# A change to a kernel

A Trainium2 kernel in raw Bass. Each change is traced through the code before it is run; then its result is given, and at the end why.

## The inputs

From the reference program:

~~~python
D_MODEL = 1024
BATCH = 1
SEQ = 256
DEPTH = 2
N_MIXERS = 2
N_HEADS = 16
HEAD_DIM = D_MODEL // N_HEADS
MOBA_BLOCK = 256
MOBA_TOPK = 3
Q_CHUNK = 32
ROPE_THETA = 10000.0
CONV_WIDTH = 3
D_FF = 2816
RMS_EPS = 1e-6
NEG_INF = -1e30
N_CONV_LAYERS = (DEPTH + 1) // 2
N_ATTN_LAYERS = DEPTH // 2
POOL_WINDOWS = (2, 4, 8, 16)
POOL_GROUP = D_MODEL // 8
POOL_WIDTH = POOL_GROUP * len(POOL_WINDOWS)
SSM_D_INNER = D_MODEL
SSM_HEAD_DIM = 64
SSM_HEADS = SSM_D_INNER // SSM_HEAD_DIM
SSM_GROUPS = 2
SSM_STATE = 128
SSM_CONV = 4
SSM_CHUNK = 128
SSM_CONV_DIM = SSM_D_INNER + 2 * SSM_GROUPS * SSM_STATE
EVEN_IN = POOL_WIDTH + SSM_D_INNER + SSM_CONV_DIM + SSM_HEADS
EVEN_MIX = POOL_WIDTH + SSM_D_INNER
FOX_HEADS = 8
FOX_HEAD_DIM = 64
FOX_WIDTH = FOX_HEADS * FOX_HEAD_DIM
MLA_HEADS = 8
MLA_NOPE = 64
MLA_ROPE = 32
MLA_V = 64
MLA_Q_RANK = 512
MLA_KV_RANK = 256
ODD_IN = 3 * FOX_WIDTH + FOX_HEADS + MLA_Q_RANK + MLA_KV_RANK + MLA_ROPE
ATTN_BLOCK = 128
LN_EPS = 1e-5
def setup_inputs(seed=0):
    out = dict(first_inputs(seed))
    for name, value in second_inputs(seed + 1).items():
        if name != "x":
            out[name + "_2"] = value
    return out
def setup_inputs(seed=0):
    import zlib
    import numpy as np
    out = dict(_drawn_inputs(seed))
    spreads = {}
    factors = {'ffn_norm': 3.149,
     'pool_scale_2': 3.271,
     'conv_b_2': 8.0,
     'q_norm_w_2': 8.0,
     'kv_norm_w_2': 8.0,
     'fgate_b_2': 36.136}
    for name, (base, spread) in spreads.items():
        noise = np.random.default_rng([zlib.crc32(name.encode()), seed]).standard_normal(out[name].shape)
        drawn = base * np.exp(spread * noise) if base else spread * noise
        out[name] = __import__('jax').numpy.asarray(drawn.astype(out[name].dtype))
    for name, factor in factors.items():
        out[name] = (out[name] * factor).astype(out[name].dtype)
    return out
~~~

## The kernel

This version passes the check below. Parts that the changes do not touch are left out, as marked.

~~~python
import itertools
from contextlib import ExitStack
import numpy as np
import concourse.bass as bass
from concourse import mybir
F32 = mybir.dt.float32
F32R = mybir.dt.float32r
ACT = mybir.ActivationFunctionType
ALU = mybir.AluOpType
AX_X = mybir.AxisListType.X
D, S, FF = 1024, 256, 2816
CW = 2048
NRAW, NHI, NLO = 4, 5, 4
NEG = -1.0e30
def weight_plan():
# ... lines 16 to 21 left out
    def head(stage, name, layer, cols):
        for k in (0, 4):
            plan.append((f"head_{stage}", "T", name, layer, cols, 512, 4, k))
    def ffn(q, up_g, up_u, g0, u0, down, layer):
        head(f"ffn{q}", (up_g, up_u), layer, [(g0, 256), (u0, 256)])
# ... lines 27 to 36 left out
    for half in range(2):
        for part in range(3):
            t("qkv"[part] + str(half), "moba_w_qkv", 0, 1024 * part + 512 * half, 512, 8, 4)
    t("moba_out", "moba_w_o", 0, 0, 1024, 8, 2)
    ffn(1, "ffn_w_up", "ffn_w_up", 0, FF, "ffn_w_down", 1)
    for k in (0, 4):
        plan.append(("z0", "T", "even_w_in_2", 0, [(512, 496), (3072, 16)], 512, 4, k))
# ... lines 44 to 47 left out
    t("z1", "even_w_in_2", 0, 1008, 264, 8, 4)
    t("z2", "even_w_in_2", 0, 1272, 264, 8, 4)
    t("even_out", "even_w_out_2", 0, 0, 1024, 12, 2)
# ... lines 51 to 82 left out
NVEC = _n
CST = {}
_n = 0
for _name, _cols in (("uo", 256), ("gt", 128), ("mask", 256), ("rope", 128), ("rope2", 64), ("cnt", 64),
                     ("ident", 128), ("gain", 8)):
    CST[_name] = _n
    _n += _cols
NCST = _n
def constants(gain):
    c = np.zeros((128, NCST), np.float32)
    i = np.arange(128)
    c[:, CST["gain"]:CST["gain"] + 8] = gain.reshape(8, 128).T
    c[:, CST["ident"]:CST["ident"] + 128] = np.eye(128, dtype=np.float32)
    c[:, CST["uo"]:CST["uo"] + 128] = (i[:, None] <= i[None, :])
    c[:, CST["uo"] + 128:CST["uo"] + 256] = 1.0
    c[:, CST["gt"]:CST["gt"] + 128] = (i[:, None] > i[None, :])
    m = np.where(i[None, :] > i[:, None], np.float32(NEG), np.float32(0))
    c[:, CST["mask"]:CST["mask"] + 256] = np.concatenate([m, np.zeros_like(m)], 1)
    for name, half in (("rope", 32), ("rope2", 16)):
        inv = np.power(np.float32(10000.0), -np.arange(half, dtype=np.float32) / np.float32(half),
                       dtype=np.float32)
        ang = np.arange(S, dtype=np.float32)[:, None] * inv[None, :]
        t = np.stack([np.cos(ang).reshape(2, 128, half), np.sin(ang).reshape(2, 128, half)], 1)
        c[:, CST[name]:CST[name] + 4 * half] = t.transpose(2, 0, 1, 3).reshape(128, 4 * half)
    for g in range(4):
        w = 2 << g
        c[:, CST["cnt"] + 16 * g:CST["cnt"] + 16 * g + 16] = (
            np.float32(1.0) / np.minimum(np.arange(16) + 1, w).astype(np.float32))
    return c
ALIGN = 512
WARM_START, WARM_BETWEEN = 25, 0
ALPHA = float((2 * 2) ** 0.25)
RMS_EPS, LN_EPS = 1e-6, 1e-5
MOBA = """
@q0 head rope0.1.0
@k0 t0.0 t0.1 t1.0 t1.1 t2.0 t2.1 +h +h t3.0 +l t3.1 t4.0 t4.1 t5.0 t5.1 rope0.1.1 t6.0 +l rope0.0.0 t6.1 t7.0
t7.1
@v0 cross0.1.0 t0.0 t0.1 t1.0 t1.1 cross0.1.1 t2.0 t2.1 t3.0 t3.1 t4.0 rope0.0.1 t4.1 cross0.0.0 +l +h t5.0 t5.1
t6.0 t6.1 cross0.0.1 t7.0 t7.1 s0 +h n0 n1
@q1 t0.0 +l t0.1 t1.0 t1.1 vcopy0 t2.0 u0 s2 t2.1 t3.0 t3.1 u1 t4.0 n2 n3 t4.1 +l u2 t5.0 s4 t5.1 u3
t6.0 t6.1 n4 n5 +l t7.0 +h t7.1 p3 u4 +h
@k1 t0.0 t0.1 s6 t1.0 rope1.1.0 n6 rope1.1.1 t1.1 u5 t2.0 t2.1 +l t3.0 +h t3.1 n7 t4.0 u6 t4.1 t5.0
t5.1 t6.0 t6.1 t7.0 cross1.1.0 rope1.0.0 t7.1
@v1 t0.0 rope1.0.1 +h +l t0.1 u7 t1.0 +l t1.1 t2.0 cross1.1.1 t2.1 t3.0 t3.1 cross1.0.0 t4.0 cross1.0.1 t4.1
t5.0 s8 n8 t5.1 n9 t6.0 p7 t6.1 +h u8 s10 vcopy1 t7.0 +h t7.1 n10 u9 s12
@moba_out +l n11 n12 t0.0 t0.1 t1.0 u10 t1.1 u11 +h n13 t2.0 p11 u12 s14 +l u13 t2.1 n14 n15
# ... lines 129 to 144 stand in the diff
@ckv t0.0 t0.1 t1.0 t1.1 t2.0 t2.1 lrms0 t3.0 t3.1 t4.0 t4.1 +h t5.0 +l +h +l t5.1 t6.0 t6.1 forget t7.0 t7.1 latent0
lrms1 +l +h fcrows f0.0 fsoft latent1 f0.1 f1.0 f1.1 fcum +l
@vf t0.0 kcopy0 t0.1 qcopy0 latent2 t1.0 t1.1 +h t2.0 s16 s17 t2.1 t3.0 t3.1 n16 s18 s19 krope t4.0 n17 u16 t4.1
vfcopy t5.0 t5.1 t6.0 t6.1 +l u17 n18 +h t7.0 +l t7.1 n19 f2.0 u18 f2.1 +h +h +l qcopy1 u19 f3.0 f3.1
@uq kcopy1 t0.0 t1.0 s20 +l p19 +h s21 s22 n20 n21 n22 t2.0 t3.0 queries0 t0.1 u20 t1.1 t2.1 +h t3.1 queries1 u21 +h
@ukv s23 t0.0 +l u22 t1.0 p21 across0.0 kvs0 t0.1 across0.1 +l t1.1
@odd_out kvs1 n23 across0.2 t0.0 u23 t0.1 across0.3 t1.0 across1.0 t1.1 +h +l across1.1 s24 s25 across1.3 t2.0
across1.2 +l n24 s26 n25 p23 n26 u24 +h t2.1 u25 s27 rows7 n27 t3.0 p25 u26 s28 s29 n28 u27 s30 s31 e4 n29 n30 n31 p27
u28 +l t3.1 u29 g4 u30 p29 u31 g5 e5 p31 +h e6 e7 g6 end
"""
def mixed_steps(text, f_stage, b):
    steps, stage = [], None
    for word in text.split():
        name = word.rstrip("0123456789.")
        numbers = tuple(int(x) for x in word[len(name):].split(".") if x)
        if word[0] == "@":
            stage = word[1:]
        elif word == "+":
            steps.append(("pump",))
        elif word in ("+h", "+l"):
            steps.append(({"+h": "pump_hi", "+l": "pump_lo"}[word],))
        elif word == "head":
            steps += head_steps(stage, b - 1)
        elif word == "headturn":
            steps.append(("headturn", stage, 1))
        elif word == "end":
            steps += [s for s in end_steps(stage, b) if s not in steps]
        elif name == "t":
            steps.append(("t", stage) + numbers)
        elif name in ("e", "g"):
            steps.append(("part", stage, 0, "eg".index(name)) + numbers)
        elif name == "f":
            steps.append(("f", f_stage) + numbers)
        else:
            steps.append((name,) + numbers)
    return steps
def end_steps(stage, b):
    kts = range(KTS[stage] - LAST[stage] * PER[stage], KTS[stage])
    out = []
    for t, j in ((0, 0), (0, 1), (1, 0)):
        out += [("part", stage, t, j, kt) for kt in kts] + [("add", b, t, j)]
        if (t, j) == (0, 1):
            out += [("stats", b, 0)] + normed_steps(b, 0, 0) + normed_steps(b, 0, 1)
    for n, kt in enumerate(kts):
        out.append(("part", stage, 1, 1, kt))
# ... lines 190 to 200 left out
def head_steps(h, b):
# ... lines 202 to 209 left out
    elif h == "z0":
# ... lines 211 to 218 left out
    elif h == "z0":
# ... lines 220 to 266 left out
def releases(s):
    if s[0] == "t":
        _, stage, kt, t = s
# ... lines 270 to 272 left out
    if s[0] == "part":
        _, stage, t, j, kt = s
# ... lines 275 to 277 left out
ENDED = {s[1] for s in STEPS if s[0] == "part"}
F_AT = {(s[1], s[2]): n + 1 for n, s in enumerate(
    x for x in STEPS if x[0] == "f" and x[3] == (0 if PLAN[f_chunk(x[1], x[2])][5] == 128 else 1))}
EVEN_RING = [s[0] + ".".join(map(str, s[1:] or (0,))) for s in STEPS if s[0] in (
    "mix", "ends", "btok", "cb", "xtok", "decay", "state", "ysum", "yoff", "yt")]
# ... lines 283 to 288 left out
def valued_at(head):
    return 1 + sum(last < head for last in VALUED)
def t_end(stage):
    return T_AT["t", stage, KTS[stage] - 1, 1]
END_STAGE = {1: "sc_out", 2: "down0", 3: "moba_out", 4: "down1", 5: "even_out", 6: "down2", 7: "odd_out", 8: "down3"}
class Seq:
    def __init__(self, eng, sem):
        self.eng, self.sem, self.n, self.past = eng, sem, 0, {}
    def wait_ge(self, sem, value):
        if self.past.get(sem.name, 0) < value:
            self.past[sem.name] = value
            self.eng.wait_ge(sem, value)
    def own(self, instruction):
        instruction.then_inc(self.sem, 1)
        self.n += 1
# ... lines 304 to 308 left out
    def take(self, shape, dt=F32):
        n = 4
        for d in shape[1:]:
            n *= d
        t = self.nc.alloc_sbuf_tensor_at(f"t{next(self.names)}", shape, dt, offset=self.at)
        self.at += (n + 31) // 32 * 32
        assert self.at <= self.limit, (self.at, self.limit)
        return t
# ... lines 317 to 319 left out
def program(nc, ctx, wts, vec, cst, rows, small, pw, x_in, out):
    sem = lambda name: ctx.enter_context(nc.semaphore(name))
# ... lines 322 to 339 left out
    sm = fixed.take([128, 56])
    st = fixed.take([128, 64])
    mhalf = fixed.take([128, 2])
    mix_base = (fixed.at + ALIGN - 1) // ALIGN * ALIGN
    ps = ctx.enter_context(nc.psum_tensor("ps", [128, 8, 512], F32))
    ident = cs[:, CST["ident"]:CST["ident"] + 128]
    UO = cs[:, CST["uo"]:CST["uo"] + 256]
    U = cs[:, CST["uo"]:CST["uo"] + 128]
    GT = cs[:, CST["gt"]:CST["gt"] + 128]
    GAIN = cs[:, CST["gain"]:CST["gain"] + 8]
    MASK = cs[:, CST["mask"]:CST["mask"] + 256]
    ROPE = cs[:, CST["rope"]:CST["rope"] + 128].rearrange("p (t c d) -> p t c d", t=2, c=2)
    ROPE2 = cs[:, CST["rope2"]:CST["rope2"] + 64].rearrange("p (t c d) -> p t c d", t=2, c=2)
    def vcol(name, i):
        return vecs[:, VEC[name] + i:VEC[name] + i + 1]
    def half_of(j):
        return slice(j * 512, (j + 1) * 512)
    def tok(t):
        return slice(t * 128, (t + 1) * 128)
    def pair(t_, m):
        return t_[:, 2 * m:2 * m + 2, :].rearrange("p k s -> p (k s)")
    area = area_at(mix_base)
    Mh, Ml = area.take([128, 8, S], F32R), area.take([128, 8, S], F32R)
    cS, cv = (area.take([128, 2, 512]) for _ in range(2))
    cy_at = area.at
    cy, prod = (area.take([128, 2, 512]) for _ in range(2))
    XF = area_at(cy_at).take([128, 8, S])
    area = area_at(mix_base)
    HTh, HTl = area.take([128, 22, S], F32R), area.take([128, 22, S], F32R)
    yg, yu, sg = (area.take([128, 2, 512]) for _ in range(3))
    area = area_at(mix_base)
    qT, kT, vp = area.take([128, 8, S]), area.take([128, 8, S]), area.take([128, 2, 1024])
    rot = area_at(brow_at)
    rot_tmp = [rot.take([128, 8, 32]) for _ in range(2)]
    Ah, Al = area.take([128, 4, S], F32R), area.take([128, 4, S], F32R)
    moba_mem = (area.take([128, 4, 384]), area.take([128, 4, 384]), area.take([128, 4, 8]))
    area = area_at(mix_base)
    zS = XN
    xb = area.take([128, 12, S])
    Ph = area.take([128, 4, S], F32R)
    us = area_at(area.at).take([128, 4, S])
    Pl = area.take([128, 4, S], F32R)
    xtok, xdt = (area.take([128, 2, D]) for _ in range(2))
    prev = area.take([128, D])
    Btok, CBm = area.take([128, 256]), area.take([128, 4, 128])
    uda, ex = area.take([128, 2, 4, 128], F32R), area.take([128, 2, 4, 128])
# ... lines 386 to 392 stand in the diff
    xdec = area_at(grow_at).take([128, D])
    sums = [area_at(brow_at + 1024 * i).take([128, S]) for i in range(4)]
    yo = area.take([128, 2, 256])
    area = area_at(mix_base)
    odd_q = area_at(area.at)
    CQh, CQl = area.take([128, 4, S], F32R), area.take([128, 4, S], F32R)
    CKh, CKl = area.take([128, 2, S], F32R), area.take([128, 2, S], F32R)
    early = area_at(area.at)
    km = area.take([128, 2, 768])
    fc, fc2 = early.take([8, S]), early.take([8, S])
    vm, vf = area.take([128, 2, 512]), area.take([128, 2, 512])
    qh, kh = area.take([66, 8, S]), area.take([66, 8, S])
    odd_mem = (area.take([128, 4, 384]), area.take([128, 4, 384]), area.take([128, 4, 8]))
    lf = area.take([128, 16])
    f_soft = [area.take([128, 16]) for _ in range(5)]
    turned_at = area_at(xt_at)
    qmT, kmT = turned_at.take([96, 8, S]), turned_at.take([96, 8, S])
    Mo_h, Mo_l = odd_q.take([128, 4, S], F32R), odd_q.take([128, 4, S], F32R)
    Oh, Ol = area_at(grow_at).take([128, 4, S], F32R), area_at(brow_at).take([128, 4, S], F32R)
    cqkv = [[XN[:, t, 0:512] for t in range(2)], [XN[:, t, 512:768] for t in range(2)]]
    qm = [XN[:, t, 0:768] for t in range(2)]
    odd_tmp = [XN[:, 0, 768 + 128 * i:896 + 128 * i].rearrange("p (h d) -> p h d", d=16) for i in range(2)]
    krt, kr2 = (XN[:, 1, 768 + 64 * i:832 + 64 * i].rearrange("p (t d) -> p t d", d=32) for i in range(2))
    s_rawread = sem("s_first_half_read")
    s_x = [sem("s_x0_loaded"), sem("s_x1_loaded")]
    s_id, s_in, s_row = sem("s_identity_loaded"), sem("s_constants_loaded"), sem("s_rows_loaded")
    s_vec, s_first, s_full = sem("s_vectors_loaded"), sem("s_first_half_chunk_loaded"), sem("s_first_x_copied")
    s_zeros = sem("s_zeros_made")
    s_raw = [sem(f"s_weights{i}_loaded") for i in range(NRAW)]
    s_hi, s_lo = sem("s_weights_hi"), sem("s_weights_lo")
    s_f, s_t = sem("s_f_chunk_done"), sem("s_t_chunk_done")
    s_half = sem("s_half_made")
    s_add, s_sq, s_stats, s_pow = sem("s_residual"), sem("s_squared"), sem("s_stats"), sem("s_rsqrt")
    s_normb = sem("s_first_normed_behind")
    s_norm, s_turn, s_xh, s_xl = sem("s_normed"), sem("s_turned"), sem("s_x_hi"), sem("s_x_lo")
    s_out = sem("s_stored")
    s_sc_c, s_sc_v, s_sc_tap = sem("s_sc_c"), sem("s_sc_cv"), sem("s_sc_tap")
    s_sc_p, s_sc_h, s_sc_l = sem("s_sc_product"), sem("s_sc_hi"), sem("s_sc_lo")
    s_sc_half, s_sc_wide = sem("s_sc_low_half_copied"), sem("s_sc_wide_summed")
    s_tap, s_cv, s_silu = sem("s_ffn_tap"), sem("s_ffn_conv"), sem("s_ffn_silu")
    s_wide, s_half_out = sem("s_ffn_wide_summed"), sem("s_ffn_wide_half_copied")
    s_headc, s_headt = sem("s_head_copied"), sem("s_head_turned")
    s_pr, s_hh, s_hl = sem("s_ffn_product"), sem("s_ffn_hi"), sem("s_ffn_lo")
    s_rope, s_cross = sem("s_roped"), sem("s_qk_turned")
    s_crossed, s_vc = sem("s_qk_copied"), sem("s_v_copied")
    s_score, s_nmax, s_exp, s_pnorm = sem("s_scores"), sem("s_maxima"), sem("s_exps"), sem("s_probs")
# ... lines 439 to 443 left out
    s_ah, s_dready, s_psum = sem("s_a"), sem("s_decay_logs"), sem("s_pool_summed")
    s_pdiff, s_mix, s_ph, s_pl = sem("s_pool_diff"), sem("s_pool_mixed"), sem("s_pool_hi"), sem("s_pool_lo")
    s_endm, s_ends, s_btm, s_bt = sem("s_end_sums"), sem("s_end_decays"), sem("s_b_turned"), sem("s_b_copied")
    s_cbm, s_cb, s_spread = sem("s_cb"), sem("s_cb_masked"), sem("s_logs_spread")
    s_after = sem("s_after_copied")
    s_decm, s_dec, s_made = sem("s_seg_sums"), sem("s_seg_exps"), sem("s_l_made")
# ... lines 450 to 468 left out
    def used(i):
# ... lines 470 to 474 left out
        if stage in ENDED and kt >= KTS[stage] - LAST[stage] * PER[stage]:
            return s_t, T_AT["part", stage, 1, 1, kt]
# ... lines 477 to 536 left out
    T_BANK = {"head_ffn0": 0, "head_ffn1": 0, "head_ffn2": 0, "head_ffn3": 0, "z0": 0, "q0": 0, "k0": 2, "v0": 0, "q1": 2, "k1": 0, "v1": 2, "cq": 2, "ckv": 0, "vf": 0}
    def t_bank(stage, t, j):
        if stage in ("z1", "z2"):
            return 3 * t if stage == "z1" else 1 + t
        return T_BANK[stage] + t if stage in T_BANK else 2 * t + j
    def t_cols(stage):
        if stage == "uq":
            return [(0, 384), (384, 768)]
        if stage in T_BANK or stage in ("z1", "z2"):
            return [(0, {"ckv": 296, "z1": 264, "z2": 264}.get(stage, 512))]
        return [(0, 512), (512, 1024)]
    def t_bank_free(stage, t, j):
# ... lines 549 to 553 left out
        if stage[:4] == "head":
# ... lines 555 to 557 left out
        return {"v0": lambda: (s_rope, ROPE_AT["rope", 0, 1, t]),
# ... lines 559 to 562 left out
                "z0": lambda: acc_free(4, 0, t),
                "z1": lambda: ((s_xcv, 6), (s_xcv, 5))[t],
                "z2": lambda: (s_us, t + 1),
                "even_out": lambda: (s_zs, (3, 5, 6, 4)[2 * t + j]),
# ... lines 567 to 588 left out
    def t_in(stage, kt, lo):
# ... lines 590 to 595 left out
        if stage == "even_out":
# ... lines 597 to 602 left out
    def t_ready(stage, kt):
# ... lines 604 to 609 left out
        if stage == "even_out":
# ... lines 611 to 614 left out
    def t_norm(stage):
        if stage[:4] == "head":
            return f_ready(stage[5:])
        return {"z0": 4, "z1": 4, "z2": 4, "cq": 6, "ckv": 6, "vf": 6}.get(stage, 2)
# ... lines 619 to 629 left out
    def even_bank_free(name):
# ... lines 631 to 634 left out
        kind = was.rstrip("0123456789.")
        k = [int(v) for v in was[len(kind):].split(".")]
        return {"mix": lambda: (s_pl, k[0] + 1), "ends": lambda: (s_ends, 1),
                "btok": lambda: (s_bt, 1), "cb": lambda: (s_cb, 1),
# ... lines 639 to 678 left out
    def spread_over(ap, n=64):
        return ap.unsqueeze(2).to_broadcast([128, ap.shape[1], n])
    def rows_of(t, j):
        return X[:, t, half_of(j)]
    def pe_program():
# ... lines 684 to 744 left out
        def t_part(step, stage, kt, t, js, passes=(0, 1, 2)):
# ... lines 746 to 752 left out
            one_tile = stage[:4] == "head" or stage in ("q0", "z0", "cq")
# ... lines 754 to 757 left out
            for part in passes:
                a, w = ((hi, H), (hi, L), (lo, H))[part]
                if one_tile and part == 2:
                    pe.wait_ge(s_xl, xl_at(t_norm(stage), t, kt // 4))
                for j in js:
                    if kt == 0 and part == 0:
                        pe.wait_ge(*t_bank_free(stage, t, j))
                    c0, c1 = cols[j]
                    ins = mm(ps[:, t_bank(stage, t, j), 0:c1 - c0], a, w[:, k, c0:c1],
                             start=kt == 0 and part == 0, stop=kt == KTS[stage] - 1 and part == 2)
# ... lines 768 to 826 left out
            for n, h in enumerate(range(first, last, 2)):
                for kt, q, p in ((0, slice(0, 256), slice(0, 256)), (1, slice(128, 256), slice(256, 384))):
                    for i in (h, h + 1):
                        ins = mm(ps[64 * (i % 2):64 * (i % 2) + 64, 7, n * S + q.start:n * S + q.stop],
                                 value_of(a, i, kt), PT[:, i % 4, p], start=kt == 0, stop=kt == 1)
            ins.then_inc(s_pv, 1)
        def cross(s, half, is_q, i0):
            pe.wait_ge(*six_free(s))
            pe.wait_ge(s_rope, max(ROPE_AT["rope", half, is_q, t] for t in range(2)))
            for i in range(2):
                for t in range(2):
                    c0 = 512 * (1 - is_q) + (2 * i0 + i) * 128
                    ins = turn(ps[:, 6, i * S + t * 128:i * S + (t + 1) * 128], XN[:, t, c0:c0 + 128], ident)
            ins.then_inc(s_cross, 1)
        def even_step(name, *k):
            ring = name + ".".join(map(str, k or (0,)))
            bank = even_bank(ring)
            pe.wait_ge(*even_bank_free(ring))
            if name == "mix":
                g = k[0]
                pe.wait_ge(s_pw, 16)
                pe.wait_ge(s_pdiff, g + 1)
                mm(ps[:, bank, 0:S], pwt[:, g, :], sums[2 * (g % 2) + (g + 1) % 2][:], start=True,
                   stop=True).then_inc(s_mix, 1)
            elif name == "ends":
                pe.wait_ge(s_dready, 1)
                mm(ps[:, bank, 0:16], GT, da[:, 0:16], start=True, stop=True)
                mm(ps[:, bank, 16:32], U, da[:, 16:32], start=True, stop=True).then_inc(s_endm, 1)
            elif name == "btok":
                pe.wait_ge(s_xs, 1)
                for g in range(2):
                    ins = turn(ps[:, bank, tok(g)], xb[:, 8 + g, 0:128], ident)
                ins.then_inc(s_btm, 1)
            elif name == "cb":
                pe.wait_ge(s_xs, 2)
                for i in range(4):
                    c, g = i // 2, i % 2
                    ins = mm(ps[:, bank, tok(i)], xb[:, 8 + g, tok(c)], xb[:, 10 + g, tok(c)], start=True, stop=True)
                ins.then_inc(s_cbm, 1)
            elif name == "xtok":
                g, t = k
                pe.wait_ge(s_xs, XBC.index(2 * g + 1) + 1)
                for i in range(4):
                    ins = turn(ps[:, bank, tok(i)], xb[:, 4 * g + i, tok(t)], ident)
                ins.then_inc(s_xtm, 1)
# ... lines 872 to 879 stand in the diff
            elif name == "state":
                g = k[0]
                pe.wait_ge(s_xdec, g + 1)
                pe.wait_ge(s_bt, 1)
                mm(ps[:, bank, :], Btok[:, tok(g)], xdec[:, half_of(g)], start=True, stop=True).then_inc(s_stm, 1)
            elif name == "ysum":
                n = k[0]
                g, c, q = n // 4, n // 2 % 2, n % 2
                pe.wait_ge(s_made, n + 1)
                pe.wait_ge(s_xdt, 2 * g + c + 1)
                for i in range(4):
                    h = 8 * g + 4 * q + i
                    ins = mm(ps[:, bank, i * 64:(i + 1) * 64], ex[:, n % 2, i, :], xdt[:, c, h * 64:(h + 1) * 64],
                             start=True, stop=True)
                ins.then_inc(s_ym, 1)
            elif name == "yoff":
                n = k[0]
                g, h0 = n // 4, 8 * (n // 4) + 4 * (n % 2)
                pe.wait_ge(s_prev, g + 1)
                mm(ps[:, bank, 0:256], xb[:, 10 + g, 128:256], prev[:, h0 * 64:(h0 + 4) * 64], start=True,
                   stop=True).then_inc(s_yom, 1)
            elif name == "yt":
                pe.wait_ge(s_gn, 2)
                for i in range(2):
                    for t in range(2):
                        ins = turn(ps[:, bank, i * S + t * 128:i * S + (t + 1) * 128],
                                   xtok[:, t, tok(2 * k[0] + i)], ident)
                ins.then_inc(s_ytm, 1)
        def latent(k):
            bank = (7, 4, 5)[k]
            pe.wait_ge(*((s_xl, xl_at(6, 1, 1)), (s_xl, xl_at(6, 0, 0)), (s_xl, xl_at(6, 0, 1)))[k])
            pe.wait_ge(s_lrms, 2 if k < 2 else 4)
            for i in range(2):
                for t in range(2):
                    ins = turn(ps[:, bank, i * S + t * 128:i * S + (t + 1) * 128],
                               cqkv[k // 2][t][:, tok(2 * (k % 2) + i)], ident)
            ins.then_inc(s_latm, 1)
        def forget_sums():
            pe.wait_ge(s_lf, 1)
            pe.wait_ge(s_xl, xl_at(6, 1, 0))
            mm(ps[0:8, 6, 0:S], lf[:, 0:8], UO, start=True, stop=False)
            mm(ps[0:8, 6, 128:S], lf[:, 8:16], U, start=False, stop=True).then_inc(s_fcm, 1)
        def across(s, a, i):
            pe.wait_ge(*six_free(s))
            if a == 0:
# ... lines 925 to 935 left out
        for s in STEPS:
# ... lines 937 to 950 left out
            elif kind == "part":
# ... lines 952 to 958 left out
            elif kind == "warmup":
                pe.wait_ge(s_zeros, 1)
                for _ in range(k[0]):
# ... lines 962 to 970 left out
            elif kind in ("mix", "ends", "btok", "cb", "xtok", "decay", "state", "ysum", "yoff", "yt"):
# ... lines 972 to 978 left out
    def act_program():
# ... lines 980 to 1037 left out
        def exps(a, h):
            H, (Pb, _, sc), k = 16 * a + h, ATT_MEM[a], h % 4
# ... lines 1040 to 1073 left out
        def even_step(name, *k):
# ... lines 1075 to 1089 left out
            elif name == "dtsoft":
                e, u, _, _, l = dt_soft
                softplus(0, e, u, l)
                activation(ah[:], sm[:, 16:32], ACT.Exp).then_inc(s_ah, 1)
# ... lines 1094 to 1097 left out
            elif name == "ends":
                act.wait_ge(s_dready, 1)
# ... lines 1100 to 1103 left out
            elif name == "btok":
# ... lines 1105 to 1110 left out
            elif name == "decay":
                n = k[0]
                act.wait_ge(s_decm, n + 1)
# ... lines 1114 to 1119 left out
            elif name == "zsilu":
                half, t = k
                c0, n = ((0, 496), (496, 264), (760, 264))[half]
                act.wait_ge(s_t, T_AT["lo", "z0", 7, 0] if half == t == 0 else t_end(f"z{half}"))
# ... lines 1124 to 1126 left out
            elif name == "gate":
# ... lines 1128 to 1133 left out
        def odd_step(name, *k):
# ... lines 1135 to 1148 left out
            elif name == "fsoft":
                e, u, _, _, l = f_soft
# ... lines 1151 to 1277 left out
    def dve_program():
        tt, ts, stt = nc.vector.tensor_tensor, nc.vector.tensor_scalar, nc.vector.scalar_tensor_tensor
        nxt = [NLO]
        def lo(i):
# ... lines 1282 to 1287 left out
            tt(wl[:, k, 0:w], wraw[:, r, 0:w], wh[:, h, 0:w].bitcast(F32), ALU.subtract).then_inc(s_lo, 1)
        def first_lo():
            sl = slice(CW // 2, CW)
            dve.wait_ge(s_hi, 1)
            tt(wl[:, 0, sl], wraw[:, 0, sl], wh[:, 0, sl].bitcast(F32), ALU.subtract).then_inc(s_lo, 1)
# ... lines 1293 to 1297 left out
        def added(b, t, j):
            xs, c = rows_of(t, j), st[:, 4 * t + j:4 * t + j + 1]
            stage = END_STAGE[b]
            dve.wait_ge(s_t, T_AT["part", stage, t, j, KTS[stage] - 1])
            if b >= 5:
                o = st[:, 16 * t + 6 * j:16 * t + 6 * j + 6]
                rs = XN[:, t, half_of(j)]
                stt(out=rs, in0=xs, scalar=ALPHA, in1=acc(t, j), op0=ALU.mult, op1=ALU.add).then_inc(s_add, 1)
                dve.wait_ge(s_add, 4 * (b - 1) + 2 * t + j + 1)
                dve.own(nc.vector.bn_stats(out=o, in_=rs))
                return
            tt(xs, acc(t, j), xs, ALU.add).then_inc(s_add, 1)
            if j == 0:
                dve.wait_ge(s_sq, 4 * b + 2 * t + 1)
                dve.own(ts(c, c, 1.0 / D, RMS_EPS, ALU.mult, ALU.add))
        def stats(b, t):
            if b < 5:
# ... lines 1315 to 1317 left out
                stt(out=c[1], in0=c[1], scalar=1.0 / D, in1=c[0], op0=ALU.mult, op1=ALU.add).then_inc(s_stats, 1)
                return
            dve.settle()
            dve.own(nc.vector.bn_aggr(out=st[:, 16 * t + 12:16 * t + 14], in_=st[:, 16 * t:16 * t + 12]))
# ... lines 1322 to 1324 left out
        def normed(b, t, j):
# ... lines 1326 to 1328 left out
            if b < 5:
                dve.wait_ge(s_pow, 2 * b + t + 1)
                stt(out=xs if b == 4 else rs, in0=xs, scalar=st[:, 4 * t + 1:4 * t + 2], in1=grow[:, sl],
# ... lines 1332 to 1336 left out
            stt(out=xs, in0=xs, scalar=sq, in1=brow[:, sl], op0=ALU.mult, op1=ALU.add).then_inc(s_norm, 1)
        def centred(b, t, j):
# ... lines 1339 to 1341 left out
            dve.own(stt(out=X[:, t, sl], in0=XN[:, t, sl], scalar=st[:, 16 * t + 12:16 * t + 13], in1=grow[:, sl],
                        op0=ALU.subtract, op1=ALU.mult))
        def other_taps(dst, src, name, col, stride, taps, tapped, done):
            for n in range(1, taps):
                for blk in range(2):
# ... lines 1347 to 1350 left out
                    ins = stt(out=o, in0=src[:, blk * S:(blk + 1) * S - n],
# ... lines 1352 to 1354 left out
                    else:
                        dve.own(ins)
        def split(parts, hi_sem, hi_at, done):
            dve.wait_ge(hi_sem, hi_at)
            for src, hi, lo_, scale in parts:
                if scale is None:
                    ins = tt(lo_, src, hi.bitcast(F32), ALU.subtract)
                else:
                    ins = stt(out=lo_, in0=src, scalar=scale, in1=hi.bitcast(F32), op0=ALU.mult, op1=ALU.subtract)
# ... lines 1364 to 1393 left out
        def maxima(a, h):
            H, (Pb, _, sc), k, bank = 16 * a + h, ATT_MEM[a], h % 4, 4 + h % 2
# ... lines 1396 to 1404 left out
        def normalise(a, h):
            H, (Pb, _, sc), k = 16 * a + h, ATT_MEM[a], h % 4
            dve.wait_ge(s_exp, H + 1)
            dve.own(nc.vector.reciprocal(sc[:, k, 6:8], sc[:, k, 4:6]))
# ... lines 1409 to 1411 left out
        def rope_half(src, dst, heads, half, tab, t, tmp, done):
            x1, x2 = src[:, :, 0:half], src[:, :, half:2 * half]
            o1, o2 = dst[:, :, 0:half], dst[:, :, half:2 * half]
            cos = tab[:, t, 0, :].unsqueeze(1).to_broadcast([128, heads, half])
            sin = tab[:, t, 1, :].unsqueeze(1).to_broadcast([128, heads, half])
            t1, t2 = tmp[0][:, 0:heads, :], tmp[1][:, 0:heads, :]
            tt(t1, x2, sin, ALU.mult)
            tt(o1, x1, cos, ALU.mult)
            tt(t2, x1, sin, ALU.mult)
            dve.own(tt(o2, x2, cos, ALU.mult))
            dve.settle()
            tt(o1, o1, t1, ALU.subtract)
            ins = tt(o2, o2, t2, ALU.add)
            if done is None:
                dve.own(ins)
            else:
                ins.then_inc(done, 1)
        def softplus(call, x, bufs):
            e, u, d, z, l = bufs
            dve.own(ts(e[:], x, -1.0, None, ALU.mult))
            dve.settle()
            tt(e[:], e[:], x, ALU.min).then_inc(s_soft_v, 1)
            dve.wait_ge(s_soft_a, 2 * call + 1)
            ts(u[:], e[:], 1.0, None, ALU.add).then_inc(s_soft_v, 1)
            dve.wait_ge(s_soft_v, 2 * call + 2)
            dve.own(ts(d[:], u[:], -1.0, None, ALU.add))
            dve.settle()
            dve.own(ts(z[:], d[:], 0.0, None, ALU.is_equal))
            dve.settle()
            dve.own(tt(d[:], d[:], z[:], ALU.add))
            dve.settle()
            dve.own(nc.vector.reciprocal(d[:], d[:]))
            dve.settle()
            dve.own(tt(d[:], d[:], e[:], ALU.mult))
            dve.wait_ge(s_soft_a, 2 * call + 2)
            dve.own(tt(l[:], l[:], z[:], ALU.add))
            dve.settle()
            dve.own(tt(l[:], l[:], d[:], ALU.mult))
        def rms(t, dst, src, n, col, squared_, stats_, powed, done, at):
            c = st[:, col:col + 1]
            dve.wait_ge(squared_, at)
            ts(c, c, 1.0 / n, RMS_EPS, ALU.mult, ALU.add).then_inc(stats_, 1)
            dve.wait_ge(powed, at)
            ts(dst, src, c, None, ALU.mult).then_inc(done, 1)
        def even_step(name, *k):
            ring = name + ".".join(map(str, k or (0,)))
            bank = even_bank(ring) if ring in EVEN_RING else None
            two = lambda ap: ap.unsqueeze(1).to_broadcast([128, 2, 16])
            v3 = lambda t_: t_[:].rearrange("p (t e) -> p t e", t=2)
            if name == "xconv":
                m = XBC[k[0]]
                other_taps(pair(xb, m), ps[:, f_bank("even", 1 + k[0]), :], "conv_w_2", 2 * m, 12, 4,
                           (s_xtap, 2 * k[0] + 2), s_xcv)
            elif name == "dtin":
                t = k[0]
                dve.wait_ge(s_t, t_end("z0") if t else T_AT["lo", "z0", 7, 0])
                tt(da[:, 16 * t:16 * t + 16], ps[:, t_bank("z0", t, 0), 496:512], sm[:, 0:16], ALU.add).then_inc(s_dtadd, 1)
            elif name == "dtsoft":
                dve.wait_ge(s_dtadd, 2)
                softplus(0, da[:], dt_soft)
                dve.own(ts(dt_[:], da[:], 0.0, None, ALU.max))
                dve.settle()
# ... lines 1474 to 1484 stand in the diff
                dve.wait_ge(s_psum, g + 1)
                stt(out=dst[:, 16:S], in0=src[:, 16:S], scalar=1.0 / (2 << g), in1=us[:, g, 16:S], op0=ALU.mult,
                    op1=ALU.subtract).then_inc(s_pdiff, 1)
            elif name == "mix":
                g = k[0]
                split([(ps[:, bank, 0:S], Ph[:, g, :], Pl[:, g, :], vcol("pool_scale_2", g))], s_ph, g + 1, s_pl)
            elif name == "cb":
                dve.wait_ge(s_cbm, 1)
                tt(CBm[:], ps[:, bank, :].rearrange("p (i l) -> p i l", i=4),
                   U.unsqueeze(1).to_broadcast([128, 4, 128]), ALU.mult).then_inc(s_cb, 1)
            elif name == "xtok":
                g, t = k
                dve.wait_ge(s_xtok, 2 * g + t + 1)
                dve.wait_ge(s_dready, 1)
                tt(by(xdt[:, t, half_of(g)]), by(xtok[:, t, half_of(g)]),
                   spread_over(dt_[:, 16 * t + 8 * g:16 * t + 8 * g + 8]), ALU.mult).then_inc(s_xdt, 1)
            elif name == "decay":
                n = k[0]
                dve.wait_ge(s_dec, n + 1)
                dve.wait_ge(s_cb, 1)
                tt(ex[:, n % 2], ex[:, n % 2],
                   CBm[:, 2 * (n // 2 % 2) + n // 4, :].unsqueeze(1).to_broadcast([128, 4, 128]),
                   ALU.mult).then_inc(s_made, 1)
            elif name == "ysum":
                n = k[0]
                g, c, q = n // 4, n // 2 % 2, n % 2
                sl = slice((8 * g + 4 * q) * 64, (8 * g + 4 * q + 4) * 64)
                dve.wait_ge(s_ym, n + 1)
                dve.wait_ge(s_xd, 2 * g + c + 1)
                tt(xtok[:, c, sl], ps[:, bank, 0:256], xtok[:, c, sl], ALU.add).then_inc(s_ysum, 1)
            elif name == "yoff":
                n = k[0]
                h0, i = 8 * (n // 4) + 4 * (n % 2), YOFF.index(n) + 1
                sl = slice(h0 * 64, (h0 + 4) * 64)
                dve.wait_ge(s_yom, i)
                dve.wait_ge(s_ysum, n + 1)
                dve.wait_ge(s_ends, 1)
                if i > 2:
                    dve.wait_ge(s_yadd, i - 2)
                tt(by(yo[:, i % 2, :]), by(ps[:, bank, 0:256]), spread_over(E1[:, h0:h0 + 4]),
                   ALU.mult).then_inc(s_yoff, 1)
                dve.wait_ge(s_yoff, i)
                tt(xtok[:, 1, sl], xtok[:, 1, sl], yo[:, i % 2, :], ALU.add).then_inc(s_yadd, 1)
            elif name == "gate":
                dve.wait_ge(s_zs, 6)
# ... lines 1530 to 1538 left out
        def odd_step(name, *k):
# ... lines 1540 to 1549 left out
            elif name == "forget":
                dve.wait_ge(s_t, t_end("ckv"))
                tt(lf[:].rearrange("p (t c) -> p t c", t=2), ps[:, 0:2, 288:296],
                   sm[:, 48:56].unsqueeze(1).to_broadcast([128, 2, 8]), ALU.add).then_inc(s_fin, 1)
                nc.vector.tensor_copy(krt, ps[:, 0:2, 256:288]).then_inc(s_fin, 1)
            elif name == "fsoft":
                dve.wait_ge(s_fin, 1)
                softplus(1, lf[:], f_soft)
                dve.own(ts(lf[:], lf[:], 0.0, None, ALU.min))
                dve.settle()
                tt(lf[:], lf[:], f_soft[4][:], ALU.subtract).then_inc(s_lf, 1)
# ... lines 1561 to 1574 left out
            elif name == "krope":
# ... lines 1576 to 1578 left out
                for t in range(2):
                    rope_half(krt[:, t:t + 1, :], kr2[:, t:t + 1, :], 1, 16, ROPE2, t, odd_tmp, None)
                    dve.settle()
                    nc.vector.tensor_copy(km[:, t, :].rearrange("p (h d) -> p h d", d=96)[:, :, 64:96],
                                          kr2[:, t, :].unsqueeze(1).to_broadcast([128, 8, 32])).then_inc(s_kv, 1)
        nc.vector.memset(Mh[:, 0, :].bitcast(F32), 0.0).then_inc(s_zeros, 1)
        nc.vector.memset(mhalf[:], -0.5).then_inc(s_half, 1)
        for s in STEPS:
# ... lines 1587 to 1595 left out
            elif kind == "square":
# ... lines 1597 to 1600 left out
                dve.own(nc.vector.tensor_tensor_reduce(
# ... lines 1602 to 1604 left out
                dve.own(ts(c[0], c[0], 1.0 / D, RMS_EPS, ALU.mult, ALU.add))
                dve.settle()
                stt(out=c[1], in0=c[1], scalar=1.0 / D, in1=c[0], op0=ALU.mult, op1=ALU.add).then_inc(s_stats, 1)
# ... lines 1608 to 1619 left out
            elif kind == "rest":
# ... lines 1621 to 1623 left out
                tt(xt_of(XTl, t, j), x, xt_of(XTh, t, j).bitcast(F32), ALU.subtract).then_inc(s_xl, 1)
# ... lines 1625 to 1630 left out
            elif kind == "full":
                t, j = k
                dve.wait_ge(s_turn, turned_at(0, t, j))
                tt(XF[:, 4 * j:4 * j + 4, tok(t)], turned(t, j), GAIN[:, 4 * j:4 * j + 4].unsqueeze(2).to_broadcast([128, 4, 128]),
# ... lines 1635 to 1688 left out
    def pool_program():
        tt, copy, memset = nc.gpsimd.tensor_tensor, nc.gpsimd.tensor_copy, nc.gpsimd.memset
# ... lines 1691 to 1694 left out
        def rsqrt(c, done):
            pool.wait_ge(s_half, 1)
            tt(c, c, mhalf[:, 0:1], ALU.pow).then_inc(done, 1)
        def pool_sums(g):
            bufs = sums[2 * (g % 2):2 * (g % 2) + 2]
            src = us[:, g, :]
            pool.wait_ge(s_us, g // 2 + 1)
            pool.wait_ge(s_in, 32)
            if g >= 2:
                pool.wait_ge(s_mix, g - 1)
            for i in range(g + 1):
                sh, dst = 1 << i, bufs[i % 2]
                if i:
                    pool.settle()
                copy(dst[:, 0:sh], src[:, 0:sh])
                pool.own(tt(dst[:, sh:S], src[:, sh:S], src[:, 0:S - sh], ALU.add))
                src = dst
            cnt = cs[:, CST["cnt"] + 16 * g:CST["cnt"] + 16 * g + 16]
            dst = bufs[(g + 1) % 2]
            pool.settle()
            pool.own(tt(dst[:, 0:16], src[:, 0:16], cnt, ALU.mult))
            pool.settle()
            tt(dst[:, 0:16], dst[:, 0:16], us[:, g, 0:16], ALU.subtract).then_inc(s_psum, 1)
        def fill(dst, value, done):
            memset(dst, value).then_inc(done, 1)
        for s in STEPS:
            kind, k = s[0], s[1:]
            if kind == "rows":
                b = k[0]
                pool.wait_ge(s_norm, normed_at(b - 1, 1, 1))
                if b == 1:
                    pool.wait_ge(s_sc_l, 2)
                elif b == 5:
                    pool.wait_ge(s_stm, 2)
                    pool.wait_ge(s_mix, 4)
                elif b == 7:
                    pool.wait_ge(s_t, T_AT["t", "odd_out", 3, 1])
                load_rows(b)
            elif kind == "square":
                pool.wait_ge(s_stats, k[0] + 1)
                rsqrt(st[:, 4 * k[0] + 1:4 * k[0] + 2], s_pow)
            elif kind == "stats":
                b, t = k
                pool.wait_ge(s_stats, 2 * b + t + 1)
                c = 4 * t + 1 if b < 5 else 16 * t + 13
# ... lines 1740 to 1755 stand in the diff
                    pool.wait_ge(s_ends, 1)
                    pool.wait_ge(s_xdt, 2 * g + 1)
                    tt(by(xdec[:, half_of(g)]), by(xdt[:, 0, half_of(g)]), spread_over(D0[:, 8 * g:8 * g + 8]),
                       ALU.mult).then_inc(s_xdec, 1)
                pool.wait_ge(s_xdt, 2 * g + t + 1)
                xc = by(xtok[:, t, half_of(g)])
                tt(xc, xc, spread_over(sm[:, 32 + 8 * g:40 + 8 * g]), ALU.mult).then_inc(s_xd, 1)
            elif kind == "gate":
                for t in range(2):
                    pool.wait_ge(s_gst, t + 1)
                    rsqrt(st[:, t:t + 1], s_gpow)
            elif kind == "lrms":
                for t in range(2):
                    c = 40 + 2 * k[0] + t
                    pool.wait_ge(s_lst, 2 * k[0] + t + 1)
                    rsqrt(st[:, c:c + 1], s_lpow)
            elif kind == "fills":
                pool.wait_ge(*x_ready(6, 7))
                fill(qh[64:66], 1.0, s_fill)
                pool.wait_ge(s_fill, 1)
                fill(kh[64:66], 1.0, s_fill)
                pool.wait_ge(s_fill, 2)
    def sp_program():
        dma = nc.sync.dma_start
        nxt = [2 * NRAW]
        def load(i):
            if i >= len(PLAN):
                return
            w, k = PLAN[i][5] * PLAN[i][6], i % NRAW
            if i >= NRAW:
                sp.wait_ge(s_hi, split_at(i - NRAW))
                sp.wait_ge(s_lo, split_at(i - NRAW))
            if i == NRAW:
                sp.wait_ge(s_rawread, 2)
            dma(wraw[:, k, 0:w], wts[i, :, 0:w]).then_inc(s_raw[k], 16)
        dma(X[:, 0, :], x_in[0, tok(0), :]).then_inc(s_x[0], 16)
        dma(X[:, 1, :], x_in[0, tok(1), :]).then_inc(s_x[1], 16)
        first = slice(CST["ident"], NCST)
        dma(cs[:, first], cst[:, first]).then_inc(s_id, 16)
        for half, done in ((0, s_first), (1, s_raw[0])):
            cols = slice(half * CW // 2, (half + 1) * CW // 2)
            dma(wraw[:, 0, cols], wts[0, :, cols]).then_inc(done, 16)
        load(1)
        dma(vecs[:], vec).then_inc(s_vec, 16)
        for i in range(2, NRAW):
# ... lines 1801 to 1803 left out
        for s in STEPS:
# ... lines 1805 to 1820 left out
            elif kind == "norm" and k[0] == 8:
                _, t, j = k
# ... lines 1823 to 1830 left out
def layout(i):
    wts = np.zeros((len(PLAN), 128, CW), np.float32)
    for n, (_, _, name, layer, cols, width, nk, k0) in enumerate(PLAN):
# ... lines 1834 to 1836 left out
        for part, (c0, m) in enumerate(cols):
            w = i[names[part % len(names)]][layer]
# ... lines 1839 to 1865 left out
~~~

## The check

Each version is built for the chip and then run in the instruction-level simulator with its race detector on. The run must end, and the outputs must be finite and agree with the reference within bounds. A version can fail by a data race, a semaphore race, a deadlock, NaN or inf, wrong values, a read of memory that it has not written, or a refusal by the build. The simulator fills memory that was never written with NaN and refuses most reads of bytes that still belong to an earlier tile.

## Change 1, to the kernel above

~~~diff
--- before.py
+++ after.py
@@ -129,16 +129,10 @@
 t3.0 p13 u14 t3.1 u15 e4 p15 e5 e6 e7 +l +h end
 """
 EVEN = """
-@z0 head spread0 xconv0 f1.0 dtsoft f1.1 xconv1 f2.0 +h xsilu0 f2.1 +h +l +l xsilu1 f3.0 f3.1 +l ends +h btok xconv2
-+h +l xconv3 f4.0 cb xconv4 decay0 spread1 +h f4.1 f5.0 f5.1 xsilu2 spread2 xsilu3 xsilu4 f6.0 f6.1 xtok0.0 decay1 +l
-xtok0.1 spread3 xconv5 f7.0 +h f7.1 +l ysum0 +h xsilu5 us0 decay2 f8.0 state0 +l ysum1 sum0 spread4 decay3 ysum2
-xtok1.0 f8.1
-@z1 t0.0 spread5 decay4 t0.1 t1.0 yoff2 t1.1 us1 +h t2.0 +l sum1 t2.1 state1 ysum3 xtok1.1 t3.0 t3.1 yoff3 spread6 +l
-decay5 t4.0 mix0 mix1 ysum4 t4.1 t5.0 t5.1 t6.0 decay6 t6.1 +l t7.0 +h t7.1 ysum5 zsilu1.0 zsilu1.1
-@z2 t0.0 ysum6 spread7 sum2 decay7 t0.1 t1.0 t1.1 t2.0 t2.1 t3.0 sum3 +h t3.1 yoff6 +l mix2 ysum7 t4.0 t4.1 t5.0 t5.1
-t6.0 t6.1 t7.0 zsilu2.0 t7.1 yoff7 zsilu2.1 mix3 +h
-@even_out gate t0.0 t0.1 t1.0 t1.1 +l t2.0 t2.1 t3.0 yt0 +h rows5 +h t3.1 yt1 +h +l yt2 yt3 t4.0 +l t4.1 t5.0 t5.1 +h
-t6.0 +l t6.1 e8 t7.0 t7.1 +h e9 e10 e11 +l end
+@z0 head xconv0 f1.0 dtsoft f1.1 xconv1 f2.0 +h xsilu0 f2.1 +h +l +l xsilu1 f3.0 f3.1 +l spread0 ends +h btok xconv2 +h +l xconv3 f4.0 cb xconv4 decay0 spread1 +h f4.1 f5.0 f5.1 xsilu2 xsilu3 xsilu4 f6.0 f6.1 xtok0.0 decay1 spread2 +l xtok0.1 xconv5 f7.0 +h f7.1 +l ysum0 +h xsilu5 us0 decay2 spread3 f8.0 state0 +l ysum1 sum0 decay3 spread4 ysum2 xtok1.0 f8.1
+@z1 t0.0 decay4 spread5 t0.1 t1.0 yoff2 t1.1 us1 +h t2.0 +l sum1 t2.1 state1 ysum3 xtok1.1 t3.0 t3.1 yoff3 +l decay5 spread6 t4.0 mix0 mix1 ysum4 t4.1 t5.0 t5.1 t6.0 decay6 spread7 t6.1 +l t7.0 +h t7.1 ysum5 zsilu1.0 zsilu1.1
+@z2 t0.0 ysum6 sum2 decay7 t0.1 t1.0 t1.1 t2.0 t2.1 t3.0 sum3 +h t3.1 yoff6 +l mix2 ysum7 t4.0 t4.1 t5.0 t5.1 t6.0 t6.1 t7.0 zsilu2.0 t7.1 yoff7 zsilu2.1 mix3 +h
+@even_out gate t0.0 t0.1 t1.0 t1.1 +l t2.0 t2.1 t3.0 yt0 +h rows5 +h t3.1 yt1 +h +l yt2 yt3 t4.0 +l t4.1 t5.0 t5.1 +h t6.0 +l t6.1 e8 t7.0 t7.1 +h e9 e10 e11 +l end
 """
 ODD = """
 @cq fills head
@@ -386,7 +380,7 @@
     pwt = area.take([128, 4, 128])
     dt_, da, E1, D0 = (area.take([128, n]) for n in (32, 32, 16, 16))
     ah = area.take([128, 16])
-    da_halves = [area.take([128, 32], F32R) for _ in range(2)]
+    da_halves = area.take([128, 2, 32], F32R)
     soft_at = area.at
     dt_soft = [area.take([128, 32]) for _ in range(5)]
     GTr = area_at(soft_at).take([128, 128], F32R)
@@ -872,8 +866,8 @@
             elif name == "decay":
                 n = k[0]
                 pe.wait_ge(s_after, 1)
+                pe.wait_ge(s_spread, n + 1)
                 for part in range(2):
-                    pe.wait_ge(s_spread, 2 * n + part + 1)
                     ins = mm(ps[:, bank, :], GTr[:], uda[:, part].rearrange("p i l -> p (i l)"),
                              start=part == 0, stop=part == 1)
                 ins.then_inc(s_decm, 1)
@@ -1474,11 +1468,21 @@
                 dve.own(tt(dt_[:], dt_[:], dt_soft[4][:], ALU.add))
                 dve.settle()
                 dve.wait_ge(s_ah, 1)
-                dah, dal = da_halves
+                dah, dal = da_halves[:, 0, :], da_halves[:, 1, :]
                 dve.own(stt(out=v3(da), in0=v3(dt_), scalar=-1.0, in1=two(ah[:]), op0=ALU.mult, op1=ALU.mult))
-                dve.own(stt(out=v3(dah), in0=v3(dt_), scalar=-1.0, in1=two(ah[:]), op0=ALU.mult, op1=ALU.mult))
+                dve.own(stt(out=dah.rearrange("p (t e) -> p t e", t=2), in0=v3(dt_), scalar=-1.0, in1=two(ah[:]), op0=ALU.mult, op1=ALU.mult))
                 dve.settle()
-                tt(dal[:], da[:], dah[:].bitcast(F32), ALU.subtract).then_inc(s_dready, 1)
+                tt(dal, da[:], dah.bitcast(F32), ALU.subtract).then_inc(s_dready, 1)
+            elif name == "spread":
+                n = k[0]
+                c, e0 = n // 2 % 2, 8 * (n // 4) + 4 * (n % 2)
+                if n == 0:
+                    dve.wait_ge(s_dready, 1)
+                else:
+                    dve.wait_ge(s_decm, n)
+                logs = da_halves[:, :, 16 * c + e0:16 * c + e0 + 4].bitcast(F32)
+                tt(uda[:], U.unsqueeze(1).unsqueeze(1).to_broadcast([128, 2, 4, 128]),
+                   logs.unsqueeze(3).to_broadcast([128, 2, 4, 128]), ALU.mult).then_inc(s_spread, 1)
             elif name == "sum":
                 g = k[0]
                 src, dst = sums[2 * (g % 2) + g % 2], sums[2 * (g % 2) + (g + 1) % 2]
@@ -1740,16 +1744,6 @@
                 rsqrt(st[:, c:c + 1], s_pow)
             elif kind == "sum":
                 pool_sums(k[0])
-            elif kind == "spread":
-                n = k[0]
-                c, e0 = n // 2 % 2, 8 * (n // 4) + 4 * (n % 2)
-                pool.wait_ge(s_dready, 1)
-                if n >= 1:
-                    pool.wait_ge(s_decm, n)
-                for part in range(2):
-                    tt(uda[:, part], U.unsqueeze(1).to_broadcast([128, 4, 128]),
-                       spread_over(da_halves[part][:, 16 * c + e0:16 * c + e0 + 4].bitcast(F32), 128),
-                       ALU.mult).then_inc(s_spread, 1)
             elif kind == "xtok":
                 g, t = k
                 if t == 0:
~~~

### Trace

1. The diff, hunk by hunk.
   - `EVEN`: `spread0` moves from just after `head` to just before `ends`. Each `spread{n}` for n≥1 now follows `decay{n-1}`. The other words keep their order.
   - `da_halves`: two [128,32] F32R tiles become one [128,2,32].
   - PE `decay`: one wait `s_spread >= n + 1` replaces two waits, `2n+1` and `2n+2`.
   - DVE `dtsoft`: `dah` and `dal` become slices of the one tile.
   - DVE `even_step` gains `spread`: one multiply over [128,2,4,128] into `uda`, incrementing `s_spread` by 1.
   - Pool loses its `spread` branch, with its waits on `s_dready` and `s_decm`.

2. Allocation. The old pair took 32·4 = 128 bytes per tile, 256 in all, and `take` rounds to 32. The new tile takes 2·32·4 = 256. `soft_at`, and so `dt_soft` and `GTr`, stay where they were. The byte offsets are also equal: part 0 at 0, part 1 at 128.

3. Writers of the halves. `dah` is `da_halves[:, 0, :]`, [128,32], and `dah.rearrange("p (t e) -> p t e", t=2)` gives [128,2,16] to match `v3(dt_)`. `dve.own(...)` followed by `dve.settle()` precedes the subtraction into `dal`, whose `.then_inc(s_dready, 1)` marks completion. `spread0` waits `s_dready >= 1`. The Trainium skill warns that program order on the Vector engine does not make a same-engine read after write safe; this wait covers `dal`, and the settle before it covers `dah`.

4. Indices of the spread. n=0: c=0, e0=0, columns 0:4. n=3: c=1, e0=4, columns 20:24. n=7: c=1, e0=12, columns 28:32. `logs` is [128,2,4]; `unsqueeze(3)` and the broadcast make [128,2,4,128]. U becomes [128,1,1,128] and then the same shape. Element (part, i, l) is U[p,l]·half[part][p, 16c+e0+i], exactly what the two Pool instructions produced.

5. Is a four-axis operand legal here? The first axis is partitions. The free axes are (2,4,128), with steps (0,0,1) for U, (32,1,0) for `logs` and (512,128,1) for `uda`. The skill page on DVE scalar operands gives `tensor_tensor` three 3-D patterns, and the SBUF page keeps the partition count in a separate field. Three free axes fit. All operands are in SBUF, start at partition 0, and are fp32 or F32R. `uda` stays F32R, so its producer still emits that dtype for the matmul.

6. Semaphore count. Eight spreads now give 8 increments. PE `decay0` waits for 1, `decay3` for 4, `decay7` for 8. The single instruction writes both parts, so one count covers `uda[:, 0]` and `uda[:, 1]`. DVE is the only printed incrementer and PE the only printed waiter.

7. Overwriting `uda`. `spread1` waits `s_decm >= 1`, raised by the last matmul of `decay0`. Matmuls complete in program order by the skill's TensorE page, so both reads have ended. `spread7` waits 7, after `decay6`. On its first use `uda` covers bytes of the previous feed-forward buffers; `s_dready` follows `dtin`, which waits for the z0 matmuls behind that layer's matmuls on PE, and DVE's own earlier work lies behind it as well. No earlier reader remains.

8. Is U loaded as DVE sees it? No constants wait is printed in `spread`. In an earlier block DVE already uses the rope tables from the same constant tile, and mask columns lie beside `uo`. The exact waits and the division of those DMAs are left out. `pool_sums` shows `s_in` reaching 32, so two transfers may be involved. Nothing printed shows the order missing, and this point cannot be settled further.

9. Can the DVE queue now block PE? Early part: DVE runs `xconv0`, `dtsoft`, `xconv1`, `spread0`, then `xconv2`, `xconv3`, `cb`, `xconv4`, `decay0`, `spread1`. PE `decay0` needs only `spread0`, and PE then continues to f4.1, f5 and f6, which feed the convolutions. DVE `decay0` waits `s_dec >= 1`, which ACT gives after `s_decm >= 1`, so the wait in `spread1` is already met. PE reaches `decay1` after f6.1 and `xtok0.0`, with `spread1` depending on nothing later.

10. Middle and end. `spread4` follows `sum0` and DVE `decay3`. `sum0` needs Pool sums, which need `us0`; PE `decay3` needs only `spread3`, placed earlier. `spread7` follows `mix0`, `mix1`, `ysum4` and `decay6`; PE performs all of these before `decay7`. PE `ysum6` needs `s_made >= 7`, given by DVE `decay6` before `spread7`. `spread` is not in the `EVEN_RING` tuple, so bank rotation is unchanged. No cycle appears.

11. Pool's lost waits. `sum` has its own `s_us`, `s_in` and `s_mix` waits. `xtok` waits `s_ends` and `s_xdt`, and DVE raises `s_xdt` only after waiting `s_dready`. `rows5` waits `s_stm >= 2` and `s_mix >= 4` before the row buffers are replaced. None of them relied on `s_decm` for its own bytes.

12. Does the DVE loop call `even_step("spread", n)`? The dispatch lies in the omitted lines around 1635 to 1688, which the diff leaves unaltered. If it is a tuple of names without `spread`, nothing raises `s_spread` and PE stops at `decay0`. The printed lines do not decide this.

13. Weighing. The riskiest new access is the single write of `uda` while PE may still read it; `dve.wait_ge(s_decm, n)` closes it. Counts, indices, operand shapes and step order all hold, so the forecast is a pass. The remaining risk is a deadlock through the unprinted dispatch, with a missing constants wait behind it.

Verdict before the run: it passes the check (chance of passing: 74 in 100).

### Result

The version passed the check.

## Why change 1 passed

A near version deadlocked:

~~~text
DeadlockException: Deadlock detected!
simulate(): machine quiescent with 64 timeline(s) still parked — deadlock:
  core 0 I-10204: parked on SemWait { wait: SyncWait { sync_type: semaphore, id: 169, ant_name: Some("s_decay_logs"), wait_mode: sem_ge_imm, wait_value: Some(1), wait_reg: None }, receive_overhead_ns: 7 }
  core 0 I-11361: parked on SemWait { wait: SyncWait { sync_type: semaphore, id: 176, ant_name: Some("s_end_decays"), wait_mode: sem_ge_imm, wait_value: Some(1), wait_reg: None }, receive_overhead_ns: 8 }
[cut]
~~~

From that version to this one:

~~~diff
--- before.py
+++ after.py
@@ -130,14 +130,8 @@
 """
 EVEN = """
-@z0 head spread0 xconv0 f1.0 dtsoft f1.1 xconv1 f2.0 +h xsilu0 f2.1 +h +l +l xsilu1 f3.0 f3.1 +l ends +h btok xconv2
-+h +l xconv3 f4.0 cb xconv4 decay0 spread1 +h f4.1 f5.0 f5.1 xsilu2 spread2 xsilu3 xsilu4 f6.0 f6.1 xtok0.0 decay1 +l
-xtok0.1 spread3 xconv5 f7.0 +h f7.1 +l ysum0 +h xsilu5 us0 decay2 f8.0 state0 +l ysum1 sum0 spread4 decay3 ysum2
-xtok1.0 f8.1
-@z1 t0.0 spread5 decay4 t0.1 t1.0 yoff2 t1.1 us1 +h t2.0 +l sum1 t2.1 state1 ysum3 xtok1.1 t3.0 t3.1 yoff3 spread6 +l
-decay5 t4.0 mix0 mix1 ysum4 t4.1 t5.0 t5.1 t6.0 decay6 t6.1 +l t7.0 +h t7.1 ysum5 zsilu1.0 zsilu1.1
-@z2 t0.0 ysum6 spread7 sum2 decay7 t0.1 t1.0 t1.1 t2.0 t2.1 t3.0 sum3 +h t3.1 yoff6 +l mix2 ysum7 t4.0 t4.1 t5.0 t5.1
-t6.0 t6.1 t7.0 zsilu2.0 t7.1 yoff7 zsilu2.1 mix3 +h
-@even_out gate t0.0 t0.1 t1.0 t1.1 +l t2.0 t2.1 t3.0 yt0 +h rows5 +h t3.1 yt1 +h +l yt2 yt3 t4.0 +l t4.1 t5.0 t5.1 +h
-t6.0 +l t6.1 e8 t7.0 t7.1 +h e9 e10 e11 +l end
+@z0 head xconv0 f1.0 dtsoft f1.1 xconv1 f2.0 +h xsilu0 f2.1 +h +l +l xsilu1 f3.0 f3.1 +l spread0 ends +h btok xconv2 +h +l xconv3 f4.0 cb xconv4 decay0 spread1 +h f4.1 f5.0 f5.1 xsilu2 xsilu3 xsilu4 f6.0 f6.1 xtok0.0 decay1 spread2 +l xtok0.1 xconv5 f7.0 +h f7.1 +l ysum0 +h xsilu5 us0 decay2 spread3 f8.0 state0 +l ysum1 sum0 decay3 spread4 ysum2 xtok1.0 f8.1
+@z1 t0.0 decay4 spread5 t0.1 t1.0 yoff2 t1.1 us1 +h t2.0 +l sum1 t2.1 state1 ysum3 xtok1.1 t3.0 t3.1 yoff3 +l decay5 spread6 t4.0 mix0 mix1 ysum4 t4.1 t5.0 t5.1 t6.0 decay6 spread7 t6.1 +l t7.0 +h t7.1 ysum5 zsilu1.0 zsilu1.1
+@z2 t0.0 ysum6 sum2 decay7 t0.1 t1.0 t1.1 t2.0 t2.1 t3.0 sum3 +h t3.1 yoff6 +l mix2 ysum7 t4.0 t4.1 t5.0 t5.1 t6.0 t6.1 t7.0 zsilu2.0 t7.1 yoff7 zsilu2.1 mix3 +h
+@even_out gate t0.0 t0.1 t1.0 t1.1 +l t2.0 t2.1 t3.0 yt0 +h rows5 +h t3.1 yt1 +h +l yt2 yt3 t4.0 +l t4.1 t5.0 t5.1 +h t6.0 +l t6.1 e8 t7.0 t7.1 +h e9 e10 e11 +l end
 """
 ODD = """
~~~

`spread` now runs on the Vector engine's in-order queue, the queue that also makes its input. `spread0` executes `dve.wait_ge(s_dready, 1)`, and `s_dready` is raised only by the last line of `dtsoft`, `tt(dal, da[:], dah.bitcast(F32), ALU.subtract).then_inc(s_dready, 1)`. The order of words in `EVEN` therefore decides. Here it reads `xconv0 f1.0 dtsoft ... f3.1 +l spread0 ends`, so the increment precedes the wait.

The near version kept `head spread0 xconv0 f1.0 dtsoft`. Its Vector queue stops at `spread0`, and the `dtsoft` behind it never issues. The message shows this: I-10204 is parked on `s_decay_logs` at 1, the name given to `s_dready`. The wait on `s_end_decays` is downstream: ACT's `ends` waits for `s_dready` too. Which engine holds each parked instruction is not printed; the first is likely the Vector wait.

On Pool the early position was harmless, because `dtsoft` ran on another queue. The later spreads wait on `s_decm`, raised by PE, and `uda` is rewritten only after `dve.wait_ge(s_decm, n)`. The rule comes from the code and from the skill's statement that the Vector queue is in order.

On a chip. No chip run of this version is shown, and a pass in the simulator leaves that open.

The trace in hindsight. Step 9 decided it: it lists `dtsoft` ahead of `spread0` on the Vector queue, though it never says that the old place would block the engine on itself. Step 13 names the `uda` overwrite as the riskiest access; the near run points to the `s_dready` order instead.

Step 8 is false in "mask columns lie beside `uo`": `uo` fills columns 0 to 255, `gt` 256 to 383, and `mask` starts at 384. It is also too broad in "division of those DMAs are left out": `first = slice(CST["ident"], NCST)` prints one part, from `ident` to the end, so `uo` is outside it.

Steps 9 and 10 say too much in "needs only `spread0`" and "needs only `spread3`": PE's `decay` also waits `s_after >= 1`, and `even_step` first waits `even_bank_free(ring)`.

Step 12 rested on left-out dispatch lines; the pass settles that doubt, and the constants doubt of step 8 for the simulator.

To carry over. When work moves to another engine's in-order queue, find the instruction that raises each semaphore it waits on; if that now sits on the same queue, check that it comes earlier in the step order.
